# A change to a kernel

A Trainium2 kernel in raw Bass. Each change is traced through the code before it is run; then its result is given, and at the end why.

## The inputs

From the reference program:

~~~python
D_MODEL = 1024
BATCH = 1
SEQ = 256
DEPTH = 2
CTX_LEN = 256
GRID_W = 64
ROPE_BASE = 10000.0
EPS = 1e-6
DA_HEADS = 4
DA_DIM = 64
DA_VDIM = 2 * DA_DIM
Q_BLOCK = 128
SW_HEADS = 8
SW_KV_HEADS = 2
SW_GROUP = SW_HEADS // SW_KV_HEADS
SW_DIM = 64
WINDOW = 128
RT_HEADS = 4
RT_KDIM = 64
RT_VDIM = 128
RT_CHUNK = 128
BRANCH_W = 512
N_BRANCH = 3
SPLIT_SIZES = (
    DA_HEADS * 2 * DA_DIM, DA_HEADS * 2 * DA_DIM, DA_HEADS * DA_VDIM,
    SW_HEADS * SW_DIM, SW_KV_HEADS * SW_DIM, SW_KV_HEADS * SW_DIM,
    RT_HEADS * RT_KDIM, RT_HEADS * RT_KDIM, RT_HEADS * RT_VDIM,
    RT_HEADS * RT_VDIM,
    N_BRANCH * D_MODEL,
)
D_IN = sum(SPLIT_SIZES)
N_EXPERTS = 16
N_GROUPS = 4
EXPERTS_PER_GROUP = N_EXPERTS // N_GROUPS
TOP_K = 2
D_EXPERT = 512
kernel_name = "hybrid_diffusion_trunk_diffattn_swa_retnet_groupmoe"
_drawn_inputs = setup_inputs
def setup_inputs(seed: int = 0) -> dict:
    key = jax.random.key(seed)
    ks = jax.random.split(key, 24)
    nrm = lambda k, shape, s: jax.random.normal(k, shape, jnp.float32) * s
    L, D, E, F = DEPTH, D_MODEL, N_EXPERTS, D_EXPERT
    gamma_logit = jnp.log(2.0 ** (5.0 + jnp.arange(RT_HEADS, dtype=jnp.float32)) - 1.0)
    return {
        "x": nrm(ks[0], (BATCH, SEQ, D), 1.0),
        "c": nrm(ks[1], (BATCH, D), 1.0),
        "ctx": nrm(ks[2], (BATCH, CTX_LEN, D), 1.0),
        "c_ctx": nrm(ks[3], (D,), 1.0),
        "w_ada": nrm(ks[4], (L, D, 6 * D), 0.5 * D ** -0.5),
        "b_ada": nrm(ks[5], (L, 6 * D), 0.01),
        "norm_mix_g": 1.0 + nrm(ks[6], (L, D), 0.05),
        "norm_ffn_g": 1.0 + nrm(ks[7], (L, D), 0.05),
        "w_in": nrm(ks[8], (L, D, D_IN), D ** -0.5),
        "diff_lambda": nrm(ks[9], (L, 4, DA_DIM), 0.1),
        "diff_subln_g": 1.0 + nrm(ks[10], (L, DA_VDIM), 0.05),
        "swa_sink": nrm(ks[11], (L, SW_HEADS), 0.5),
        "ret_decay": gamma_logit + nrm(ks[12], (L, 2, RT_HEADS), 0.1),
        "ret_gn_g": 1.0 + nrm(ks[13], (L, RT_HEADS * RT_VDIM), 0.05),
        "w_branch": nrm(ks[14], (L, N_BRANCH, BRANCH_W, D), BRANCH_W ** -0.5),
        "w_out": nrm(ks[15], (L, D, D), D ** -0.5),
        "router_w": nrm(ks[16], (D, E), D ** -0.5),
        "router_b": nrm(ks[17], (E,), 0.01),
        "w_exp_gate": nrm(ks[18], (L, E, D, F), D ** -0.5),
        "w_exp_up": nrm(ks[19], (L, E, D, F), D ** -0.5),
        "w_exp_down": nrm(ks[20], (L, E, F, D), F ** -0.5),
        "final_g": 1.0 + nrm(ks[21], (D,), 0.05),
    }
def setup_inputs(seed=0):
    import zlib
    import numpy as np
    out = dict(_drawn_inputs(seed))
    spreads = {}
    factors = {'swa_sink': 8.0}
    for name, (base, spread) in spreads.items():
        noise = np.random.default_rng([zlib.crc32(name.encode()), seed]).standard_normal(out[name].shape)
        drawn = base * np.exp(spread * noise) if base else spread * noise
        out[name] = jnp.asarray(drawn.astype(out[name].dtype))
    for name, factor in factors.items():
        out[name] = (out[name] * factor).astype(out[name].dtype)
    return out
~~~

## The kernel

This version passes the check below. Parts that the changes do not touch are left out, as marked.

~~~python
import math
from contextlib import ExitStack
import numpy as np
import concourse.bass as bass
from concourse import mybir
ALU = mybir.AluOpType
ACT = mybir.ActivationFunctionType
AX = mybir.AxisListType
F32 = mybir.dt.float32
BF16 = mybir.dt.bfloat16
I32 = mybir.dt.int32
P = 128
D = 1024
KD = D // P
SEQ = 256
CTX = 256
TOK = CTX + SEQ
NT = TOK // P
XT = CTX // P
DEPTH = 2
GRID_W = 64
EPS = 1e-6
HD = 64
SCALE = HD ** -0.5
DA_H, SW_H, SW_KV, RT_H = 4, 8, 2, 4
WINDOW = P
BW = 512
KB = BW // P
EXPERTS = 16
GROUPS = 4
FE = 512
KF = FE // P
COLS = 256
RING = 6
TILE = KD * COLS
CAPS = ((P,) * 4 + (96,) * 6 + (64,) * 6, (64,) * EXPERTS)
# ... lines 37 to 40 left out
MODS = 6 * KD
# ... lines 42 to 48 stand in the diff
DIRECT = 8
C_ID, C_COS, C_SIN, C_TRI, C_ONE, C_TOK, C_MUP, C_MLO, C_E, C_PRI, C_TIE, C_NUM, C_END = (int(v) for v in np.cumsum(
    [0, P, SEQ, SEQ, P, P, 2 * NT, P, P, EXPERTS, EXPERTS, EXPERTS, P]))
TAB = 384
def shape_constants():
# ... lines 54 to 56 left out
    rows, cols = (t // GRID_W).astype(np.float32), (t % GRID_W).astype(np.float32)
# ... lines 58 to 90 left out
    pieces, at, col = [], 0, 0
# ... lines 92 to 94 left out
        at, col = at + w, col + FE * w // P
    return pieces
def stores(cap):
    return sum(n for _, _, n, _ in token_pieces(cap))
def weight_tiles():
    order, slots, expert_slots = [], [], []
    last, fills = [None] * RING, [0] * RING
    at = 0
    def add(key):
        nonlocal at
        s = at % RING
        fills[s] += 1
        order.append(key)
        slots.append((s, fills[s], last[s]))
        last[s] = key
        at += 1
# ... lines 111 to 135 left out
        at = 2 * first
# ... lines 137 to 140 left out
        self.engine, self.sem, self.n = engine, sem, 0
# ... lines 142 to 145 left out
class Moe:
    def __init__(self, sem, name):
# ... lines 148 to 156 left out
        self.hidT_kept = sem(name + "_hidden_kept")
        self.y_act = sem(name + "_y_kept_act")
        self.y_dve = sem(name + "_y_kept_dve")
        self.rows = sem(name + "_rows_in")
        self.y = sem(name + "_y_out")
class More:
    def __init__(self, sem, name):
        self.go = sem(name + "_go")
        self.idx = sem(name + "_tokens_in")
        self.rows = sem(name + "_rows_in")
        self.weights = sem(name + "_weights_in")
        self.rowsT = sem(name + "_rows_turned")
        self.kept = sem(name + "_rows_kept")
# ... lines 170 to 176 left out
        self.y = sem(name + "_y_out")
def trunk(nc, x, c, ctx, c_ctx, w_ada, b_ada, norm_mix_g, norm_ffn_g, w_in, diff_lambda, diff_subln_g,
# ... lines 179 to 195 left out
    with ExitStack() as stack:
        def sb(name, cols, dt=F32):
            return stack.enter_context(nc.sbuf_tensor(name, [P, cols], dt))
        def sem(name):
            return stack.enter_context(nc.semaphore(name))
        res = sb("residual", NT * D)[:, :].rearrange("p (t d) -> p t d", t=NT)
        hT = sb("hT", KD * TOK)[:, :].rearrange("p (k t) -> p k t", k=KD)
# ... lines 203 to 205 left out
        mods = sb("mods", DEPTH * 2 * 2 * KD)[:, :].rearrange("p (l c m) -> p l c m", l=DEPTH, c=2)
# ... lines 207 to 218 left out
        rstd = sb("rstd", NT)
# ... lines 220 to 236 left out
        top, wsel, dest = small("top", 1), small("wsel", 2), small("dest", 2)
# ... lines 238 to 248 left out
        def region(at, n):
            assert at + n <= ARENA
            return arena[:, at:at + n]
        def chunks(at, k, n=TOK):
            return region(at, k * n).rearrange("p (k t) -> p k t", k=k)
        cqT, ckT, cv, cg = chunks(2048, 2), chunks(3072, 2), chunks(4096, NT, BW), chunks(0, NT, BW)
# ... lines 255 to 259 left out
        bk_raw = region(20992, TOK)
        rope_tmp = chunks(23040, 2, SEQ)
        fin_tmp = [region(14848, BW), None, region(23552, BW)]
# ... lines 263 to 269 stand in the diff
        lam_in = region(0, DEPTH * 4 * HD)
        lam_t = region(512, DEPTH * 2 * HD)
        rows_in = chunks(1024, 2, P)
# ... lines 273 to 280 left out
        f_tok = chunks(19968, NT - XT, D)
        ffn_row = chunks(6144, 4, D)
        h_tok = chunks(10240, NT, D)
# ... lines 284 to 290 stand in the diff
        ident = cst[:, C_ID:C_ID + P]
# ... lines 292 to 299 left out
        PC_SUB, PC_GN = 0, DEPTH
        ps = stack.enter_context(nc.psum_tensor("ps", [P, 8, 512], F32))
# ... lines 302 to 304 left out
        expert_in = [[sem(f"expert_{name}{way}_in") for name in ("gate", "up", "down")] for way in range(2)]
        ada_ready = sem("ada_ready")
        ident_in, cond_in, bias_in = sem("ident_in"), sem("cond_in"), [sem(f"bias{n}_in") for n in range(4)]
# ... lines 308 to 311 left out
        lam_exp, gam_ready = sem("lam_exp"), sem("gam_ready")
# ... lines 313 to 321 stand in the diff
        max_ready, divided = sem("max_ready"), sem("probs_divided")
# ... lines 323 to 328 left out
        g1_in, ffn_in, g2_in, fg_in = sem("g1_rows_in"), sem("ffn_rows_in"), sem("g2_rows_in"), sem("fg_row_in")
# ... lines 330 to 339 left out
        picked = [sem(f"results_of_tile{i}_in") for i in range(NT)]
        x_done, f_ready, out_done = sem("x_done"), sem("final_ready"), sem("out_done")
        y_scaled = sem("y_scaled")
        moe = Moe(sem, "moe")
        more = [More(sem, f"more{l}") for l in range(DEPTH)]
# ... lines 345 to 351 stand in the diff
        def projections(l):
# ... lines 353 to 355 left out
            def turned(col, dst, n, toks, keeper):
                for i in range(n):
                    c = col + P * i
                    out.append((c // COLS, "T", c % COLS, P, dst[:, i, :], toks, keeper))
            def rows(col, dst, width, first, keeper):
                for c in range(col, col + width, COLS):
# ... lines 362 to 370 stand in the diff
            rows(BV, bv, P, 0, "dve")
# ... lines 372 to 375 left out
        jobs = [projections(l) for l in range(DEPTH)]
# ... lines 377 to 379 left out
        n_jobs = [len(js) for js in jobs]
# ... lines 381 to 395 left out
        def released(eng, l, i):
            c = units[l][i][0] == "c"
            eng.wait_ge(c_masked if c else exps_ready, of_kind(l, i, "c" if c else "ab"))
# ... lines 399 to 405 stand in the diff
            stream, at = [], 0.0
            def add(cost, *entry):
                nonlocal at
                stream.append((entry, at))
                at += cost
            def job(i):
                wt, form, _, width, _, tok, _ = jobs[l][i]
# ... lines 413 to 432 stand in the diff
                    for g in range(1, ADA_GROUPS):
# ... lines 434 to 471 left out
            after[nc + nb + na + 1] += [("roots", 0)] + [("norm", 0, t) for t in range(first_tile(l), NT)]
# ... lines 473 to 480 left out
            for entry, t in stream:
                while steps and steps[0][0] <= t:
                    plan.append(steps.pop(0)[1])
                plan.append(entry)
            return plan + [entry for _, entry in steps]
# ... lines 486 to 494 stand in the diff
        def slot(n):
# ... lines 496 to 503 left out
        def arrived(eng, n):
            return eng.wait_ge(slot_in[slots[n][0]], 16 * slots[n][1])
        def multiplied(key):
            kind, l, j = key
# ... lines 508 to 514 stand in the diff
            if kind == "out":
                return wo_ready, 2 * before(nq, l + 1)
            return (moe.gate, moe.up, moe.down)[j], EXPERTS * l + EXPERTS - 1
        def cap_of(l, i):
# ... lines 519 to 524 stand in the diff
            k = KF if j == 2 else KD
# ... lines 526 to 539 left out
        def _(sp):
# ... lines 541 to 577 left out
            for l in range(DEPTH):
                t0 = first_tile(l)
                conds = (0, 1) if t0 == 0 else (1,)
# ... lines 581 to 587 stand in the diff
                for cnd in conds:
                    mod_row(l, cnd, 2, g_row[:, cnd, :], g1_in)
                for cnd in conds:
# ... lines 591 to 673 left out
        def _(pe):
# ... lines 675 to 691 left out
            def mods_turn(l):
                pe.wait_ge(mods_row, ADA_GROUPS * l + 1)
                for q in range(4):
                    last = pe.transpose(ps[:, 7, P * q:P * (q + 1)], mod_rows(l, 0)[:, 0, P * q:P * (q + 1)], ident)
                last.then_inc(mods_turned, 1)
            pe.wait_ge(ident_in, 16)
            pe.wait_ge(cond_in, 32)
            pe.transpose(ps[:, 0, 0:2 * KD], rows_in[0:2 * KD, 0, :], ident[0:2 * KD, 0:2 * KD]).then_inc(cols_turned, 1)
            pe.wait_ge(cond_ready, 1)
            for j in range(DIRECT):
                ada_tile(0, j)
# ... lines 703 to 723 stand in the diff
                    n = banked[l].index(("job", i))
# ... lines 725 to 737 stand in the diff
                def scores(i):
# ... lines 739 to 741 left out
                    if i == 0 or units[l][i - 1][0] != kind:
                        of = made_before(l, kind)
                        pe.wait_ge(proj_act, before(n_act, l) + sum(j[6] != "dve" for j in of))
                        pe.wait_ge(proj_dve, before(n_dve, l) + sum(j[6] == "dve" for j in of))
# ... lines 746 to 827 left out
# ... lines 828 to 834 stand in the diff
                        pe.wait_ge(fin_done, 2 * l + 2)
                        bank = 2 + j
# ... lines 837 to 854 left out
                def branch(v, k):
                    b_n, m = divmod(v - GB * l, KD)
                    n = place[("branch", l, 4 * BRANCH_ORDER[b_n] + m // 2)]
                    if k == 0:
                        if m % 2 == 0:
                            arrived(pe, n)
                        if m == 0 and b_n == 1:
                            pe.wait_ge(o_kept, base + sum(u[0] != "a" for u in units[l]))
# ... lines 863 to 870 left out
# ... lines 871 to 877 stand in the diff
                        unit(*at)
                    elif what == "turn_o":
                        turn_o(*at)
# ... lines 881 to 1040 left out
        def _(act):
# ... lines 1042 to 1053 left out
            for cnd, at in ((1, 0), (0, KD)):
                ins = act.activation(cond[:, :, 1 - cnd], ps[:, 0, at:at + KD], ACT.Silu)
            ins.then_inc(cond_ready, 1)
            sq = 0
            def squares(ready, junk_at, of, to=NT):
                nonlocal sq
                for t in range(of, to):
                    ready(t)
                    if sq:
                        act.wait_ge(sq_ready, sq)
                    act.activation(junk_at, res[:, t, :], ACT.Square, accum_out=ss[:, t:t + 1]).then_inc(sq_ready, 1)
                    sq += 1
                act.wait_ge(sq_ready, sq)
                act.activation(rstd[:, of:to], ss[:, of:to], ACT.Sqrt, bias=eps[:, :], scale=1.0 / D)\
                   .then_inc(std_ready, 1)
# ... lines 1069 to 1074 stand in the diff
                    if l > 0:
# ... lines 1076 to 1093 stand in the diff
                        act.wait_ge(gam_ready, 1)
                    for f in range(2):
                        if h >= 1:
                            act.wait_ge(ret_done, RT_H * l + h)
# ... lines 1098 to 1101 left out
                rope = before(n_rope, l)
                def job(i):
                    nonlocal rope
# ... lines 1105 to 1111 stand in the diff
                        return
                    n = tok.stop - tok.start
                    if rope >= 2:
                        act.wait_ge(rope_done, rope - 1)
                    for half in range(0, P, 2 * HD // 4):
                        other = half + 32 if half % HD == 0 else half - 32
                        act.activation(rope_tmp[half:half + 32, rope % 2, :], bank[other:other + 32, n - SEQ:n], ACT.Copy)
                    act.activation(dst[:, tok], bank[:, 0:n], ACT.Copy).then_inc(proj_act, 1)
                    rope += 1
# ... lines 1121 to 1136 left out
                def keep_turned(i):
# ... lines 1138 to 1143 left out
                    act.activation(probT[:, 0:n], ps[:, 4, 0:n], ACT.Copy).then_inc(pt_act, 1)
# ... lines 1145 to 1147 left out
                def branch_roots(b):
                    act.wait_ge(fin_sq, 2 * l + (1 if b == 2 else 2))
                    a, r = (ssc, rsc) if b == 2 else (ssh, rsh)
                    act.activation(r[:, t0:NT, :], a[:, t0:NT, :], ACT.Sqrt, bias=eps[:, :], scale=1.0 / P)\
# ... lines 1152 to 1158 stand in the diff
                    if b == 2:
                        ins = act.activation(dst, src, ACT.Copy, scale=p_col[:, PC_GN + KB * l + j:PC_GN + KB * l + j + 1])
                    else:
                        ins = act.activation(dst, src, ACT.Copy, scale=p_col[:, PC_SUB + l:PC_SUB + l + 1])
                    ins.then_inc(oT_ready, 1)
                def gate(v):
# ... lines 1165 to 1167 left out
                    act.activation(sig[:, v % 2, P * t0:TOK], ps[:, 0, P * t0:TOK], ACT.Tanh, scale=0.5).then_inc(sig_ready, 1)
# ... lines 1169 to 1174 stand in the diff
                        exps(*at)
                    elif what == "cols":
                        act.wait_ge(cols_turned, 2)
                        act.activation(p_col[:, :], ps[:, 6, 0:NCOL], ACT.Copy).then_inc(cols_kept, 1)
# ... lines 1179 to 1183 left out
                    elif what == "store_mods":
                        store_mods(act, *at)
                        for cap in sorted(set(CAPS[l]) - {P}):
                            slots_of = [s for s in range(EXPERTS) if CAPS[l][s] == cap]
                            rows = y_v[slots_of[0]:slots_of[-1] + 1, cap:P, :].rearrange("e q d -> q e d")
# ... lines 1189 to 1221 left out
                def rows_of_expert(i):
                    act.wait_ge(moe.rowsT, EXPERTS * l + i + 1)
                    keep_rows(cap_of(l, i)).then_inc(moe.rowsT_act, 1)
# ... lines 1225 to 1233 stand in the diff
                    for p, (at, wid, n, _) in enumerate(token_pieces(cap)):
# ... lines 1235 to 1241 stand in the diff
                for i in range(EXPERTS):
                    k, cols = EXPERTS * l + i, FE * cap_of(l, i) // P
# ... lines 1244 to 1246 left out
                    act.activation(silu_e[:, 0:cols], ps[:, 0, 0:cols], ACT.Silu).then_inc(moe.silu, 1)
# ... lines 1248 to 1252 left out
                largest = act.value_load(count_i[0:1, 0:1], min_val=0, max_val=TOK)
                with act.If(largest > MORE):
                    m = more[l]
                    rounds = P * nq[l] // MORE
                    act.wait_ge(moe.y, stored(l, EXPERTS - 1))
                    with act.Fori(0, EXPERTS) as s:
                        with act.Fori(1, rounds) as r:
                            k = s * (rounds - 1) + r
                            act.wait_ge(m.rowsT, k)
                            keep_rows(MORE).then_inc(m.kept, 1)
                            act.wait_ge(m.up, k)
                            act.activation(silu_e[:, 0:256], ps[:, 0, 0:256], ACT.Silu).then_inc(m.silu, 1)
# ... lines 1265 to 1276 stand in the diff
        def _(dve):
# ... lines 1278 to 1315 left out
            def modulation(l, g):
# ... lines 1317 to 1322 left out
                ins = dve.tensor_tensor(row, ps[:, 7, :], row, ALU.add)
                if g != 1:
                    step(ins)
                    part = slice(P // 2, P) if g == 0 else slice(0, P // 2)
                    ins = dve.scalar_tensor_tensor(out=row[part, :], in0=row[part, :], scalar=1.0, in1=gain[part, l, :],
                                                   op0=ALU.add, op1=ALU.mult)
                ins.then_inc(mods_row, 1)
            def keep_mods(l):
# ... lines 1331 to 1356 stand in the diff
                        step(dve.tensor_tensor(ret_t[:, f, :], ret_t[:, f, :], ret_c[:, 2 + f, :], ALU.mult))
                    dve.tensor_tensor(ret_tab[:, h, :, :].rearrange("p j u -> p (j u)"), ret_t[:, 0, :], ret_t[:, 1, :],
                                      ALU.add).then_inc(ret_done, 1)
                def roped(dst, is_bk, n):
# ... lines 1361 to 1364 left out
                    if is_bk:
                        dve.wait_ge(rope_done, n + 1)
                        for kv in range(SW_KV):
                            for half in range(2):
                                ins = dve.tensor_copy(bkT[HD * half:HD * (half + 1), kv, :],
                                                      dst[HD * kv:HD * (kv + 1), :])
                                step(ins) if (kv, half) != (1, 1) else ins.then_inc(bk_done, 1)
                rope = before(n_rope, l)
                def job(i):
                    nonlocal rope
                    wt, form, at, width, dst, tok, keep = jobs[l][i]
                    if keep == "dve":
# ... lines 1377 to 1383 stand in the diff
                        rope += 1
                base = before(n_units, l)
                def maxima(i):
# ... lines 1387 to 1392 left out
                    if kind == "c":
                        if i >= 2:
                            dve.wait_ge(o_ready, g - 1)
                        for j in range(2):
                            for half in range(nk // 256):
                                near, at, cols = (t < XT) == (half == 0), P * (t % XT), slice(256 * half, 256 * (half + 1))
# ... lines 1399 to 1508 left out
                for what, *at in plans[l]:
                    if what == "job" and at[1] == KD - 1:
# ... lines 1511 to 1516 stand in the diff
                        mixers_constants()
                    elif what == "table":
# ... lines 1519 to 1535 left out
                for t in range(t0, NT):
                    cnd = int(t >= XT)
                    for half in range(2):
                        v = 2 * before(nq, l) + 2 * (t - t0) + half
                        cols = slice(512 * half, 512 * (half + 1))
# ... lines 1541 to 1543 left out
                        step(dve.tensor_tensor(mix_tmp[:, cols], ps[:, 4 + half, :], g_row[:, cnd, cols], ALU.mult))
                        dve.tensor_tensor(res[:, t, cols], res[:, t, cols], mix_tmp[:, cols], ALU.add)\
# ... lines 1546 to 1552 stand in the diff
                    step(dve.scalar_tensor_tensor(out=h_tok[:, t, :], in0=res[:, t, :], scalar=rstd[:, t:t + 1],
                                                  in1=ffn_row[:, cnd, :], op0=ALU.mult, op1=ALU.mult))
# ... lines 1555 to 1635 left out
                def rows_of_expert(i):
                    dve.wait_ge(moe.rowsT, EXPERTS * l + i + 1)
                    keep_rows(cap_of(l, i)).then_inc(moe.rowsT_dve, 1)
                def hidden_of_expert(i):
                    dve.wait_ge(moe.hidT, EXPERTS * l + i + 1)
                    keep_hidden(cap_of(l, i)).then_inc(moe.hidT_kept, 1)
                def results_of_expert(i):
                    k, cap = EXPERTS * l + i, cap_of(l, i)
# ... lines 1644 to 1652 stand in the diff
                    if i > 0:
# ... lines 1654 to 1656 left out
                    dve.tensor_tensor(hid_e[:, 0:cols], silu_e[:, 0:cols], ps[:, 1, 0:cols], ALU.mult).then_inc(moe.hid, 1)
# ... lines 1658 to 1664 left out
                with dve.If(largest > MORE):
                    m = more[l]
                    rounds = P * nq[l] // MORE
                    dve.wait_ge(moe.y, stored(l, EXPERTS - 1))
                    with dve.Fori(0, EXPERTS) as s:
                        with dve.Fori(1, rounds) as r:
                            k = s * (rounds - 1) + r
                            dve.wait_ge(m.rowsT, k)
                            keep_rows(MORE).then_inc(m.kept, 1)
# ... lines 1674 to 1676 left out
# ... lines 1677 to 1684 stand in the diff
                    y1, y2 = y_tok[:, i, 0, :], y_tok[:, i, 1, :]
                    step(dve.scalar_tensor_tensor(out=y2, in0=y2, scalar=wsel[:, i, 1:2], in1=y1,
# ... lines 1687 to 1694 stand in the diff
                step(dve.reciprocal(rstd[:, t:t + 1], rstd[:, t:t + 1]))
                dve.scalar_tensor_tensor(out=f_tok[:, t - XT, :], in0=res[:, t, :], scalar=rstd[:, t:t + 1],
                                         in1=fg_row, op0=ALU.mult, op1=ALU.mult).then_inc(f_ready, 1)
        @block.gpsimd
        def _(pool):
# ... lines 1700 to 1719 left out
            for l in range(DEPTH):
# ... lines 1721 to 1730 left out
                pool.wait_ge(listed, 32 * before(nq, l + 1))
# ... lines 1732 to 1734 left out
                for i in range(1, EXPERTS):
                    pool.wait_ge(moe.rowsT, EXPERTS * l + i)
                    pool.sem_inc(pool_step, 1)
                    s = RUN[l][i]
                    gather(idx_all[:, s:s + 1], cap_of(l, i), moe.rows)
                pool.wait_ge(moe.y, stored(l, EXPERTS - 1))
                largest = pool.value_load(count_i[0:1, 0:1], min_val=0, max_val=TOK)
                with pool.If(largest > MORE):
                    m = more[l]
                    rounds = P * nq[l] // MORE
# ... lines 1745 to 1768 left out
def kernel(**inputs):
# ... lines 1770 to 1777 left out
    for name, a in values:
        arrays[f"in_{name}"] = a
        args.append(nc.dram_tensor(f"in_{name}", a.shape, _mybir.dt.from_np(a.dtype), kind="ExternalInput").ap())
# ... lines 1781 to 1784 left out
~~~

## The check

Each version is built for the chip and then run in the instruction-level simulator with its race detector on. The run must end, and the outputs must be finite and agree with the reference within bounds. A version can fail by a data race, a semaphore race, a deadlock, NaN or inf, wrong values, a read of memory that it has not written, or a refusal by the build. The simulator fills memory that was never written with NaN and refuses most reads of bytes that still belong to an earlier tile. The race detector takes semaphore waits and drains, with what follows from them, as order. Queue order serves between TensorE's matmuls and transposes, except in the row-tile case below; on another engine it does not order a compute instruction's write after an earlier compute instruction's read, whatever the distance. It also counts as data races, when nothing orders them, two engines on one PSUM bank and 32-partition quadrant, reads included; two matmuls from different row tiles of one tiling mode into one bank and quadrant; and two Pool instructions in which different Q7 cores both read or both write the same 16 partitions, the cores being counted from each operand's start partition. A wait on an engine's compute instruction covers its earlier compute instructions. Most reads of SBUF or PSUM bytes last written under another tensor's name are refused, padding included.

## Change 1, to the kernel above

~~~diff
--- before.py
+++ after.py
@@ -42,7 +42,8 @@
 AQ, AK, AV, BQ, BK, BV, CQ, CK, CV, CG, GATES = (int(v) for v in np.cumsum(
     [0, 512, 512, 512, 512, 128, 128, 256, 256, 512, 512]))
 W_IN_TILES = GATES // COLS
-IN_ORDER = tuple(range(CQ // COLS, W_IN_TILES)) + tuple(range(BQ // COLS, CQ // COLS)) + tuple(range(BQ // COLS))
+IN_ORDER = (tuple(range(CV // COLS, CG // COLS)) + tuple(range(CQ // COLS, CV // COLS)) + tuple(range(CG // COLS, W_IN_TILES))
+            + tuple(range(BQ // COLS, CQ // COLS)) + tuple(range(BQ // COLS)))
 ADA_GROUPS = 3
 ADA_TILES = ADA_GROUPS * KD
 ADA_W = MODS * P // ADA_GROUPS
@@ -263,7 +264,7 @@
         oT = [chunks(12288, KB), chunks(20992, KB), chunks(2048, KB)]
         yT = [region((4096 if m < 4 else 16896) + TOK * m, TOK) for m in range(KD)]
         sig = chunks(23040, 2, TOK)
-        xn = chunks(18944, NT, D)
+        diag = chunks(1280, NT, P)
         junk = region(14336, 512).bitcast(BF16)
         ret_c = region(15872, 8 * TAB).rearrange("p (a u) -> p a u", a=4)
         ret_t = chunks(18944, 2, 2 * TAB)
@@ -284,7 +285,7 @@
         junk2 = region(17920, 512).bitcast(BF16)
         second_set = [region(20992, 2 * TILE), region(3072, 2 * TILE), region(3072 + 2 * TILE, 2 * TILE)]
         rows_e, rowsT_e = region(0, D), chunks(1024, KD, P)
-        y_e = region(2048, D)
+        y_e, y_odd = region(2048, D), region(11264, D)
         mix_tmp = region(2048, D)
         y_tok = region(3072, 2 * NT * D).rearrange("p (t c d) -> p t c d", t=NT, c=2)
         silu_e, hid_e, hidT_e = region(14336, FE), region(14848, FE), chunks(15360, KF, P)
@@ -313,9 +314,8 @@
         mods_a = sem("mods_a_ready")
         mods_turned, mods_out = sem("mods_turned"), sem("mods_out")
         ret_pow, ret_done = sem("ret_pow"), sem("ret_done")
-        sq_ready, std_ready, xn_ready = sem("sq_ready"), sem("std_ready"), sem("xn_ready")
-        rstd_ready = sem("rstd_ready")
-        xn_turned, h_act, h_dve = sem("xn_turned"), sem("h_kept_act"), sem("h_kept_dve")
+        sq_ready, std_ready, diag_ready = sem("sq_ready"), sem("std_ready"), sem("diag_ready")
+        x_turned, h_act, h_dve = sem("x_turned"), sem("h_kept_act"), sem("h_kept_dve")
         proj_ready, proj_act, proj_dve = sem("proj_ready"), sem("proj_kept_act"), sem("proj_kept_dve")
         rope_done, bk_done = sem("rope_done"), sem("bk_done")
         s_ready, c_masked, exps_ready = sem("scores_ready"), sem("c_masked"), sem("exps_ready")
@@ -345,7 +345,7 @@
         dve_step, pool_step = sem("dve_step"), sem("pool_step")
         nq = [NT - first_tile(l) for l in range(DEPTH)]
         def roots(l, n):
-            return sum(2 + q for q in nq[:l]) + n
+            return sum(NT + q for q in nq[:l]) + n
         rows_of = [1 if first_tile(l) else 2 for l in range(DEPTH)]
         def before(counts, l):
             return sum(counts[:l])
@@ -362,9 +362,11 @@
                     w = min(COLS, width)
                     part = dst[:, :, c - col:c - col + w]
                     out.extend((c // COLS, "tok", c % COLS, w, part, t, keeper) for t in range(first, NT))
+            for t in range(NT):
+                for c in range(CV, CG, COLS):
+                    out.append((c // COLS, "tok", c % COLS, COLS, cv[:, :, c - CV:c - CV + COLS], t, "dve"))
             turned(CQ, cqT, 2, q, "dve")
             turned(CK, ckT, 2, k, "dve")
-            rows(CV, cv, BW, 0, "dve")
             rows(CG, cg, BW, first_tile(l), "silu")
             turned(BQ, bqT, 4, q, "rope")
             out.append((BK // COLS, "T", BK % COLS, P, bk_raw, k, "bk"))
@@ -399,7 +401,6 @@
         def keys(unit):
             return CTX if unit[2] < XT else TOK
         GB = 3 * KD
-        NORM = 2 * KD
         def mixer_plan(l):
             q_cols = TOK - P * first_tile(l)
             us = lambda n: max(n / 512 * 0.858, 0.224)
@@ -413,20 +414,27 @@
                 for k in range(KD):
                     add(us(tok.stop - tok.start if form == "T" else width), "job", i, k)
             begins, ada = {}, iter(range(DIRECT, ADA_TILES))
+            for t in (0, "mods", 1, 2, 3) if l == 0 else (0, 1, 2, 3):
+                if t == "mods":
+                    add(0.45, "mods_turn", 0)
+                    continue
+                add(1.7, "turn_in", t)
+                for i in ((), (0,), (1, 2), (3, 4, 5, 6, 7))[t]:
+                    job(i)
+            if l == 0:
+                add(0.1, "cols")
             for n, wt in enumerate(IN_ORDER):
                 begins[n] = at
-                mine = [i for i, j in enumerate(jobs[l]) if j[0] == wt]
-                if (l, n) == (0, 1):
-                    add(0.1, "cols")
-                if 1 <= n <= RT_H:
-                    add(0, "powers", n - 1)
+                mine = [i for i, j in enumerate(jobs[l]) if j[0] == wt and i >= 2 * NT]
+                if 2 <= n < 2 + RT_H:
+                    add(0, "powers", n - 2)
                 for i in mine:
                     job(i)
                     if n >= W_IN_TILES - 2 and mine.index(i) % 2 == 1:
                         j = 2 * (n - (W_IN_TILES - 2)) + mine.index(i) // 2
                         add(0.45, "turn_o", 2, j)
-                if 1 <= n <= RT_H:
-                    add(0, "table", n - 1)
+                if 2 <= n < 2 + RT_H:
+                    add(0, "table", n - 2)
                 if l == 0:
                     for _ in range(ada_after(n) - ada_after(n - 1)):
                         add(0.858, "ada", 0, next(ada))
@@ -486,9 +494,17 @@
         plans = [mixer_plan(l) for l in range(DEPTH)]
         banked = [[("job", e[1]) if e[0] == "job" else ("turn_o", e[2]) for e in plan
                    if (e[0] == "job" and e[2] == 0) or e[:2] == ("turn_o", 2)] for plan in plans]
+        def bank_of(l, n):
+            if n < 2 * NT:
+                return ((0, 1, 6), (0, 1, 6, 7))[l][n % (3 + l)]
+            return n % 2
         def kept(l, n):
             what, i = banked[l][n]
             return (oT_ready, 2 * KB * l + i + 1) if what == "turn_o" else kept_by(l, i)
+        def kept_ahead(eng, l, n):
+            same = [m for m in range(n) if bank_of(l, m) == bank_of(l, n)]
+            if same:
+                eng.wait_ge(*kept(l, same[-1]))
         def made_before(l, kind):
             end = {"c": IN_ORDER.index(BQ // COLS), "b": IN_ORDER.index(0), "a": W_IN_TILES}[kind]
             return [j for j in jobs[l] if IN_ORDER.index(j[0]) < end]
@@ -508,7 +524,7 @@
             if kind == "ada":
                 return ada_ready, ADA_TILES * l + j + 1
             if kind == "in":
-                return proj_ready, before(n_jobs, l) + sum(IN_ORDER.index(job[0]) <= IN_ORDER.index(j) for job in jobs[l])
+                return proj_ready, before(n_jobs, l) + max(i for i, job in enumerate(jobs[l]) if job[0] == j) + 1
             if kind in ("gate", "branch"):
                 return (gate_ready if kind == "gate" else br_ready,
                         GB * l + KD * BRANCH_ORDER.index(j // 4) + 2 * (j % 4) + 2)
@@ -519,6 +535,8 @@
             return CAPS[l][RUN[l][i]]
         def stored(l, i):
             return 16 * (sum(stores(c) for m in range(l) for c in CAPS[m]) + sum(stores(cap_of(l, m)) for m in range(i + 1)))
+        def y_of(i):
+            return y_odd if i % 2 else y_e
         def in_two_banks(l, i):
             return sum(c > 64 for m in range(l) for c in CAPS[m]) + sum(cap_of(l, m) > 64 for m in range(i + 1))
         def expert_weights(l, i, j):
@@ -581,7 +599,7 @@
                 while order[n] != ("out", l, 0):
                     load(n)
                     n += 1
-                    if n == DIRECT + 1:
+                    if n == DIRECT + 2:
                         late_params()
                 sp.wait_ge(oT_ready, 2 * KB * (l + 1))
                 sp.wait_ge(mods_out, 64 * (l + 1))
@@ -703,21 +721,16 @@
             for l in range(DEPTH):
                 t0 = first_tile(l)
                 lo = t0 * P
-                for u in range(NORM):
-                    cnd, k = divmod(u, KD)
-                    if k == 0:
-                        pe.wait_ge(xn_ready, NT * l + 2 * cnd + 2)
-                    if u == 4 and l == 0:
-                        mods_turn(0)
-                    if u >= 4:
-                        v = NORM * l + u - 4
-                        pe.wait_ge(h_act if v % 2 else h_dve, v // 2 + 1)
-                    for i in range(2):
-                        last = pe.transpose(ps[:, u % 4, P * i:P * (i + 1)],
-                                            xn[:, 2 * cnd + i, P * k:P * (k + 1)], ident)
-                    last.then_inc(xn_turned, 1)
-                pe.wait_ge(h_act, KD * (l + 1))
-                pe.wait_ge(h_dve, KD * (l + 1))
+                def turn_in(t):
+                    pe.wait_ge(diag_ready, NT * l + t + 1)
+                    if t >= 2:
+                        pe.wait_ge(h_act, NT * l + t - 1)
+                        pe.wait_ge(h_dve, NT * l + t - 1)
+                    for k in range(KD):
+                        last = pe.matmul(ps[:, 2 + 2 * (t % 2) + k // 4, P * (k % 4):P * (k % 4 + 1)],
+                                         res[:, t, P * k:P * (k + 1)], diag[:, t, :], start=True, stop=True)
+                        if k % 4 == 3:
+                            last.then_inc(x_turned, 1)
                 base = before(n_units, l)
                 def job(i, k):
                     wt, form, at, width, dst, tok, keep = jobs[l][i]
@@ -725,13 +738,16 @@
                     w = kview(place[("in", l, wt)])
                     if k == 0:
                         arrived(pe, place[("in", l, wt)])
-                        if n >= 2:
-                            pe.wait_ge(*kept(l, n - 2))
+                        kept_ahead(pe, l, n)
+                        if i < 2 * NT:
+                            pe.wait_ge(h_act, NT * l + tok + 1)
+                            pe.wait_ge(h_dve, NT * l + tok + 1)
+                    bank = bank_of(l, n)
                     if form == "T":
-                        last = pe.matmul(ps[:, n % 2, 0:tok.stop - tok.start], w[:, k, at:at + width], hT[:, k, tok],
+                        last = pe.matmul(ps[:, bank, 0:tok.stop - tok.start], w[:, k, at:at + width], hT[:, k, tok],
                                          start=(k == 0), stop=(k == KD - 1))
                     else:
-                        last = pe.matmul(ps[:, n % 2, 0:width], hT[:, k, P * tok:P * (tok + 1)], w[:, k, at:at + width],
+                        last = pe.matmul(ps[:, bank, 0:width], hT[:, k, P * tok:P * (tok + 1)], w[:, k, at:at + width],
                                          start=(k == 0), stop=(k == KD - 1))
                     if k == KD - 1:
                         last.then_inc(proj_ready, 1)
@@ -828,7 +844,7 @@
                 def turn_o(b, j):
                     if b == 2:
                         n = banked[l].index(("turn_o", j))
-                        pe.wait_ge(*kept(l, n - 2))
+                        kept_ahead(pe, l, n)
                         pe.wait_ge(fin_done, 2 * l + 1)
                         bank = n % 2
                     else:
@@ -871,7 +887,10 @@
                 for what, *at in plans[l]:
                     if what == "job":
                         job(*at)
+                    elif what == "turn_in":
+                        turn_in(*at)
                     elif what == "cols":
+                        pe.wait_ge(proj_dve, 6)
                         pe.wait_ge(param_in, 16 * PARAMS)
                         pe.transpose(ps[:, 6, 0:NCOL], rows_in[0:NCOL, 1, :], ident[0:NCOL, 0:NCOL]).then_inc(cols_turned, 1)
                     elif what == "unit":
@@ -1069,6 +1088,9 @@
             act.wait_ge(eps_set, 1)
             def tile_done(l, i):
                 act.wait_ge(x_done, before(nq, l) + i + 1)
+            def scale_first(l, i):
+                act.wait_ge(picked[i], 32 * (l + 1))
+                act.activation(y_tok[:, i, 0, :], y_tok[:, i, 0, :], ACT.Copy, scale=wsel[:, i, 0:1]).then_inc(y_scaled, 1)
             for l in range(DEPTH):
                 t0 = first_tile(l)
                 def ready(t):
@@ -1076,18 +1098,30 @@
                         tile_done(l - 1, t - first_tile(l - 1))
                     elif t in (0, XT):
                         act.wait_ge(x_in if t else ctx_in, 16)
-                for cnd in range(2):
-                    squares(ready, junk, XT * cnd, XT * (cnd + 1))
-                    act.wait_ge(rstd_ready, 2 * l + cnd + 1)
-                    for t in range(XT * cnd, XT * (cnd + 1)):
-                        act.activation(xn[:, t, :], res[:, t, :], ACT.Copy, scale=rstd[:, t:t + 1]).then_inc(xn_ready, 1)
-                act.wait_ge(mods_a, l + 1)
-                for u in range(1, NORM, 2):
-                    cnd, k = divmod(u, KD)
-                    act.wait_ge(xn_turned, NORM * l + u + 1)
-                    act.activation(hT[:, k, 2 * P * cnd:2 * P * (cnd + 1)], ps[:, u % 4, 0:2 * P], ACT.Identity,
-                                   bias=mods[:, l, cnd, k:k + 1], scale=mods[:, l, cnd, KD + k:KD + k + 1])\
-                       .then_inc(h_act, 1)
+                def keep_in(t):
+                    cnd = t // XT
+                    act.wait_ge(mods_a, l + 1)
+                    act.wait_ge(x_turned, 2 * (NT * l + t + 1))
+                    for k in range(4, KD):
+                        ins = act.activation(hT[:, k, P * t:P * (t + 1)], ps[:, 3 + 2 * (t % 2), P * (k - 4):P * (k - 3)],
+                                             ACT.Identity, bias=mods[:, l, cnd, k:k + 1],
+                                             scale=mods[:, l, cnd, KD + k:KD + k + 1])
+                    ins.then_inc(h_act, 1)
+                if l == 0:
+                    for t in range(NT):
+                        squares(ready, junk, t, t + 1)
+                else:
+                    scale_first(l - 1, 0)
+                    scale_first(l - 1, 1)
+                    squares(ready, junk, 0, 1)
+                    scale_first(l - 1, 2)
+                    scale_first(l - 1, 3)
+                    keep_in(0)
+                    squares(ready, junk, 1, 2)
+                    squares(ready, junk, 2, 3)
+                    keep_in(1)
+                    keep_in(2)
+                    squares(ready, junk, 3, 4)
                 def powers(h):
                     if h == 0:
                         act.wait_ge(ret_in, 16 * (l + 1))
@@ -1105,7 +1139,7 @@
                     wt, form, at, width, dst, tok, keep = jobs[l][i]
                     if keep == "dve":
                         return
-                    bank = ps[:, banked[l].index(("job", i)) % 2, :]
+                    bank = ps[:, bank_of(l, banked[l].index(("job", i))), :]
                     act.wait_ge(proj_ready, before(n_jobs, l) + i + 1)
                     if keep == "silu":
                         act.activation(dst[:, tok, :], bank[:, 0:width], ACT.Silu).then_inc(proj_act, 1)
@@ -1152,7 +1186,7 @@
                        .then_inc(fin_std, 1)
                 def keep_o(b, j):
                     act.wait_ge(o_turned, 2 * KB * l + KB * (b == 0) + j + 1)
-                    bank = banked[l].index(("turn_o", j)) % 2 if b == 2 else 2 + j
+                    bank = bank_of(l, banked[l].index(("turn_o", j))) if b == 2 else 2 + j
                     src, dst = ps[:, bank, P * t0:TOK], oT[b][:, j, P * t0:TOK]
                     if (l, b, j) == (0, 2, 0):
                         act.wait_ge(cols_scaled, 1)
@@ -1169,6 +1203,8 @@
                 for what, *at in plans[l]:
                     if what == "job" and at[1] == KD - 1:
                         job(at[0])
+                    elif what == "turn_in" and (l == 0 or at[0] == NT - 1):
+                        keep_in(*at)
                     elif what == "unit":
                         unit(*at)
                     elif what == "exps":
@@ -1225,9 +1261,9 @@
                 def results_of_expert(i):
                     k, cap = EXPERTS * l + i, cap_of(l, i)
                     act.wait_ge(moe.down, k + 1)
-                    if k > 0:
-                        act.wait_ge(moe.y, stored(l, i - 1))
-                    act.activation(y_e[:, 0:512], ps[:, 5, :], ACT.Copy).then_inc(moe.y_act, 1)
+                    if k > 1:
+                        act.wait_ge(moe.y, stored(l, i - 2))
+                    act.activation(y_of(i)[:, 0:512], ps[:, 5, :], ACT.Copy).then_inc(moe.y_act, 1)
                     act.wait_ge(moe.y_act, k + 1)
                     if cap > 64:
                         act.wait_ge(moe.y_dve, in_two_banks(l, i))
@@ -1235,7 +1271,7 @@
                         cols = D // n
                         for part in range(n):
                             act.dma_start(y_v[RUN[l][i], at:at + wid, cols * part:cols * (part + 1)],
-                                          y_e[wid * part:wid * (part + 1), 512 * p:512 * p + cols]).then_inc(moe.y, 16)
+                                          y_of(i)[wid * part:wid * (part + 1), 512 * p:512 * p + cols]).then_inc(moe.y, 16)
                 if l + 1 < DEPTH:
                     act.wait_ge(mods_out, 64 * (l + 2))
                 rows_of_expert(0)
@@ -1265,12 +1301,10 @@
                             act.wait_ge(m.down, k)
                             act.activation(y_e[:, 0:512], ps[:, 5, :], ACT.Copy).then_inc(m.y_kept, 1)
                             act.wait_ge(m.y, k * 32)
-                for n in range(nq[l]):
-                    act.wait_ge(picked[n], 32 * (l + 1))
-                    act.activation(y_tok[:, n, 0, :], y_tok[:, n, 0, :], ACT.Copy, scale=wsel[:, n, 0:1])\
-                       .then_inc(y_scaled, 1)
             def ready(t):
                 tile_done(DEPTH - 1, t - XT)
+            for i in range(nq[DEPTH - 1]):
+                scale_first(DEPTH - 1, i)
             for t in range(XT, NT):
                 squares(ready, junk2, t, t + 1)
         @block.vector
@@ -1331,26 +1365,26 @@
                 dve.wait_ge(mods_turned, l + 1)
                 dve.tensor_copy(mods[:, l, :, :].rearrange("p r (c q) -> p r c q", c=4),
                                 ps[:, 7, :].rearrange("p (q c r) -> p r c q", q=4, c=4)[:, 0:2, :, :]).then_inc(mods_a, 1)
-            def inverse_roots(l, cnd):
-                dve.wait_ge(std_ready, roots(l, cnd + 1))
-                part = rstd[:, XT * cnd:XT * (cnd + 1)]
-                dve.reciprocal(part, part).then_inc(rstd_ready, 1)
+            def diagonal(l, t):
+                dve.wait_ge(std_ready, roots(l, t + 1))
+                step(dve.reciprocal(rstd[:, t:t + 1], rstd[:, t:t + 1]))
+                dve.tensor_scalar(diag[:, t, :], ident, rstd[:, t:t + 1], None, ALU.mult).then_inc(diag_ready, 1)
+            def keep_in(l, t):
+                cnd = t // XT
+                dve.wait_ge(x_turned, 2 * (NT * l + t) + 1)
+                for k in range(4):
+                    ins = dve.tensor_scalar(hT[:, k, P * t:P * (t + 1)], ps[:, 2 + 2 * (t % 2), P * k:P * (k + 1)],
+                                            mods[:, l, cnd, KD + k:KD + k + 1], mods[:, l, cnd, k:k + 1], ALU.mult, ALU.add)
+                ins.then_inc(h_dve, 1)
             for l in range(DEPTH):
                 t0 = first_tile(l)
                 lo = P * t0
                 if l == 0:
-                    inverse_roots(0, 0)
-                inverse_roots(l, 1)
-                if l == 0:
+                    for t in range(NT):
+                        diagonal(0, t)
                     modulation(0, 0)
                     keep_mods(0)
-                dve.wait_ge(mods_a, l + 1)
-                for u in range(0, NORM, 2):
-                    cnd, k = divmod(u, KD)
-                    dve.wait_ge(xn_turned, NORM * l + u + 1)
-                    dve.tensor_scalar(hT[:, k, 2 * P * cnd:2 * P * (cnd + 1)], ps[:, u % 4, 0:2 * P],
-                                      mods[:, l, cnd, KD + k:KD + k + 1], mods[:, l, cnd, k:k + 1], ALU.mult, ALU.add)\
-                       .then_inc(h_dve, 1)
+                    dve.wait_ge(mods_a, 1)
                 def table(h):
                     dve.wait_ge(ret_pow, 2 * (RT_H * l + h + 1))
                     for f in range(2):
@@ -1377,7 +1411,7 @@
                         dve.wait_ge(proj_ready, before(n_jobs, l) + i + 1)
                         out_ap = dst[:, tok] if form == "T" else dst[:, tok, 0:width]
                         n = width if form == "tok" else tok.stop - tok.start
-                        dve.tensor_copy(out_ap, ps[:, banked[l].index(("job", i)) % 2, 0:n]).then_inc(proj_dve, 1)
+                        dve.tensor_copy(out_ap, ps[:, bank_of(l, banked[l].index(("job", i))), 0:n]).then_inc(proj_dve, 1)
                     elif keep != "silu":
                         dve.wait_ge(*kept_by(l, i))
                         roped(dst, keep == "bk", rope)
@@ -1511,6 +1545,8 @@
                         job(at[0])
                     elif what == "unit":
                         unit(*at)
+                    elif what == "turn_in" and (l == 0 or at[0] == NT - 1):
+                        keep_in(l, *at)
                     elif what == "divide":
                         after_exps(*at)
                     elif what == "cols":
@@ -1546,7 +1582,7 @@
                            .then_inc(x_mixed, 1)
                     if t > t0:
                         keep_h2(t - 1)
-                    dve.wait_ge(std_ready, roots(l, 2 + t - t0 + 1))
+                    dve.wait_ge(std_ready, roots(l, NT + t - t0 + 1))
                     step(dve.reciprocal(rstd[:, t:t + 1], rstd[:, t:t + 1]))
                     if t == t0:
                         dve.wait_ge(ffn_in, 32 * before(rows_of, l + 1))
@@ -1644,9 +1680,9 @@
                     if cap > 64:
                         cols = 512 if cap == P else D // 4
                         dve.wait_ge(moe.down, k + 1)
-                        if k > 0:
-                            dve.wait_ge(moe.y, stored(l, i - 1))
-                        dve.tensor_copy(y_e[:, 512:512 + cols], ps[:, 6, 0:cols]).then_inc(moe.y_dve, 1)
+                        if k > 1:
+                            dve.wait_ge(moe.y, stored(l, i - 2))
+                        dve.tensor_copy(y_of(i)[:, 512:512 + cols], ps[:, 6, 0:cols]).then_inc(moe.y_dve, 1)
                 rows_of_expert(0)
                 for i in range(EXPERTS):
                     k, cols = EXPERTS * l + i, FE * cap_of(l, i) // P
@@ -1677,8 +1713,7 @@
                             dve.wait_ge(m.hidT, k)
                             keep_hidden(MORE).then_inc(m.hidT_kept, 1)
                             dve.wait_ge(m.y, k * 32)
-                dve.wait_ge(g2_in, 16 * before(rows_of, l + 1))
-                for i in range(n):
+                def combine(i):
                     t, cnd = t0 + i, int(t0 + i >= XT)
                     dve.wait_ge(picked[i], 32 * (l + 1))
                     dve.wait_ge(y_scaled, before(nq, l) + i + 1)
@@ -1687,8 +1722,23 @@
                                                   op0=ALU.mult, op1=ALU.add))
                     step(dve.tensor_tensor(y2, y2, g2_row[:, cnd, :], ALU.mult))
                     dve.tensor_tensor(res[:, t, :], res[:, t, :], y2, ALU.add).then_inc(x_done, 1)
-                    if l + 1 < DEPTH and i == XT:
-                        inverse_roots(l + 1, 0)
+                dve.wait_ge(g2_in, 16 * before(rows_of, l + 1))
+                if l + 1 < DEPTH:
+                    dve.wait_ge(mods_a, l + 2)
+                    combine(0)
+                    diagonal(l + 1, 0)
+                    combine(1)
+                    keep_in(l + 1, 0)
+                    diagonal(l + 1, 1)
+                    combine(2)
+                    keep_in(l + 1, 1)
+                    diagonal(l + 1, 2)
+                    combine(3)
+                    keep_in(l + 1, 2)
+                    diagonal(l + 1, 3)
+                else:
+                    for i in range(n):
+                        combine(i)
             dve.wait_ge(fg_in, 16)
             for t in range(XT, NT):
                 dve.wait_ge(std_ready, roots(DEPTH, t - XT + 1))
~~~

### Trace

1. Hunks in order.
 - `IN_ORDER` now starts with the CV tiles.
 - `xn` goes; `diag` takes arena 1280..1792.
 - `y_odd` takes arena 11264..12288.
 - Semaphores `xn_ready`, `rstd_ready` and `xn_turned` go; `diag_ready` and `x_turned` come.
 - `roots` counts NT per layer instead of 2.
 - CV jobs move first, two per token tile.
 - The plan gains `turn_in` and `mods_turn`; `powers`/`table` shift by one tile.
 - `bank_of` and `kept_ahead` replace `n % 2` and `n - 2`.
 - The "in" release uses the largest job index; `late_params` moves to `DIRECT + 2`.
 - PE turns and scales by a matmul with `diag`, into banks 2..5.
 - ACT and DVE `keep_in` fill hT.
 - Expert results alternate between `y_e` and `y_odd`, with waits on `stored(l, i - 2)`.
 - The combine at the end of layer 0 is interleaved with layer 1's norm.

2. Tile numbers: CQ=2304, CK=2560, CV=2816, CG=3328, GATES=3840, so `IN_ORDER` is 11,12,9,10,13,14,6,7,8,0..5. Jobs 0..7 alternate tiles 11 and 12 over tokens 0..3. Release of tile 11 is at job 6, count 7, and of tile 12 at count 8. PE runs jobs 0; 1,2; 3..7, and later tiles filter `i >= 2 * NT`, so each job runs once and in index order. The `late_params` load follows order entry 9. `weight_tiles` and `ada_after` are left out, so ada placement among the loads cannot be checked further.

3. Is the matmul right? `res[:, t, ...]` is stationary, `diag` moving; the product is `res.T @ diag`, the turned tile with each token column scaled by its rstd. Both operands are SBUF fp32 and 128 columns fit a bank. Four `start=True` groups in one bank do not accumulate further, so clearing bits harms nothing. `diagonal` steps the reciprocal before the `tensor_scalar` that reads it.

4. Banks of `turn_in`: t=0 uses 2,3; t=1 uses 4,5; t=2 reuses 2,3 after `h_act` and `h_dve` reach 1; t=3 reuses 4,5 after 2. DVE reads the even bank after `2 * (NT * l + t) + 1`, when PE has passed to the odd one; ACT waits for both halves. No shared bank remains.

5. Job banks, layer 0: 0,1,6,0,1,6,0,1, then n=8 on 0 waiting for job 6. Bank 6 is next written by the `cols` transpose; `pe.wait_ge(proj_dve, 6)` covers jobs 0..5, thus jobs 2 and 5. In layer 1 they are 0,1,6,7 twice; n=8 waits for job 4, n=9 for job 5. Bank 7's modulation traffic for layer 1 ends before the experts, since ACT waits `mods_out, 64 * (l + 2)`. How DVE's plan treats a `mods_turn` entry is in lines left out.

6. Does the interleave at the layer boundary lock? The root counts: layer 0 gives 4 + 4 = 8, so `diagonal(1, 0)` waits for 9, the first layer 1 root, which ACT makes after `x_done` 1 from `combine(0)`. ACT scales tiles 2,3, then `keep_in(0)` waits for `x_turned` 10, which PE gives after `diag_ready` 5. DVE does `combine(1)`, then `keep_in(1, 0)` at 9. `diagonal(1, 1)` waits for 10, from ACT's squares of tile 1, which follow `keep_in(0)`. PE's `turn_in(2)` needs `h` at 5 and `diag_ready` 7; DVE's `diagonal(1, 2)` needs root 11, which ACT makes before its `keep_in(1)`. The last, root 12, follows `keep_in(2)`, which needs only `turn_in(2)`. Everything advances. The final roots start at 8 + 6 = 14, as `roots(DEPTH, ...)` says.

7. Arena of `diag`: 1280 begins where `rows_in` ends. cg (0..2048) covers it, but its Silu writes wait for `proj_ready` of jobs that PE runs after `turn_in(3)`. In layer 1 it covers part of `rowsT_e` (1024..2048); the DVE write follows `picked`, itself after all expert stores, hence after PE's last read. The cv writes over `y_tok` follow `x_done` through squares, root and `diag_ready`, so the combine's reads are ordered.

8. Arena of `y_odd`: 11264..12288 lies just past `y_tok` and `second_set` (both end at 11264) and on `h_tok[:, 1, :]`. Its first write is at expert 1, after gathered rows came back and were multiplied. The lines that store h and wait for it are left out; nothing printed shows an open read.

9. The stores of results. ACT issues, per expert, DMAs each with `.then_inc(moe.y, 16)`. The buffer guard was `stored(l, i - 1)`, everything issued so far. It is now `if k > 1: act.wait_ge(moe.y, stored(l, i - 2))`. Trips in layer 0:
 - Expert 0: no wait, fills `y_e`, issues `stores(cap)` DMAs, s0 in number.
 - Expert 1: k=1, no wait, fills `y_odd`, issues its s1 DMAs on the same semaphore while expert 0's may be in flight.
 - Expert 2: waits for 16·s0, then overwrites `y_e`.

10. Can expert 1's increments meet expert 2's wait? The semaphore holds increments from both experts, up to 16·(s0 + s1). The Trainium skill's DMA page (Bandwidth & Descriptors) says completion is not FIFO per issuing engine, and that two DMAs in flight on one semaphore let a wait for the earlier pass on the later one's engine completions. So 16·s0 can be reached with part of expert 0's read of `y_e` outstanding.

11. Does another wait close it? Before expert 1's DMAs, ACT waits in `results_of_expert` only on `moe.down`, `moe.y_act` and, for a large cap, `moe.y_dve`: compute counts, none from a store. DVE's guard of `y_of(i)[:, 512:...]` uses the same partial count. Pool waits on `moe.y` only after the last expert. Middle trip i=7: it waits for experts 0..5 with expert 6 in flight, the same ambiguity. Layer 1, i=0: `range(-1)` is empty, so the wait is layer 0's full total, sound. Last trip i=15 has it again. Nothing separates the two parities.

12. Weighing. The interleave, banks and arena of the norm rewrite hold on the printed lines. The shared `moe.y` with two experts' stores outstanding does not: from expert 2 of layer 0 the wait can be met by different increments, and overwriting `y_e` under an unfinished store follows from it. The ambiguous wait itself is met first, so a semaphore race is the forecast; a data race on `y_e` is the alternative naming.

Verdict before the run: it fails with a semaphore race (chance of passing: 13 in 100).

### Result

The version failed with a semaphore race.

~~~text
SemaphoreRace: Activation (I-8072) waits for semaphore $219 moe_y_out >= 16, which can be met by Activation (I-8054) (incremented it to 16) and also by Activation (I-8064) (incremented it to 32): on hardware the wait may pass after either.
~~~

## Trying a fix

Steps 9 to 11 found it: I-8072 is ACT's wait at expert 2, count 16 for expert 0's store I-8054; expert 1's store I-8064 raises the same `moe_y_out` to 32. Expert i's stores must follow completion of expert i-1's; this also protects DVE's wait.

~~~diff
--- before.py
+++ after.py
@@ -1268,4 +1268,6 @@
                     if cap > 64:
                         act.wait_ge(moe.y_dve, in_two_banks(l, i))
+                    if k > 0:
+                        act.wait_ge(moe.y, stored(l, i - 1))
                     for p, (at, wid, n, _) in enumerate(token_pieces(cap)):
                         cols = D // n
~~~

Each expert's increments now follow a wait for all earlier ones, so neither the ACT nor the DVE wait for `stored(l, i - 2)` can be met by them out of turn. Both buffers stay: filling still precedes the new wait, and the totals of `moe.y` are unchanged. That wait needs only stores already issued, so it adds no deadlock. The remaining risk is the layer boundary and the `y_odd` arena, which the first fault may have hidden. Chance of passing: 77 in 100.

The patched version passed the check.

The run confirms that the added wait removes the race, and that the first fault hid no second one that the check finds; the patched version was not run on a chip. It cures the fault with more order than needed: the stores of two experts are never in flight together, an overlap that the change allowed. The "must" in the try is therefore too strict. With a semaphore for each of the two buffers, expert i's stores would follow the wait for expert i-2's on the same semaphore, and the overlap could stay; Pool and the other waits for the full total would then need both counts. Filling one buffer during the other's store remains. Within a layer, from expert 1 on, ACT's own guard `stored(l, i - 2)` is now redundant, because the new wait of the expert before has already passed that count. DVE's guard is the only printed wait on `moe.y` before DVE's own fill.

## Why change 1 failed

A wait for a count is sound when each increment that it does not count is ordered after the wait, or after the increments that it does count. The DMA page of the Trainium skill supplies the other half: completion is not FIFO per issuing engine. Before the change, `stored(l, i - 1)` under `if k > 0` covered all stores issued so far. A chip could be harmed: `y_e` may be overwritten while a store still reads it.

The trace in hindsight. The forecast was right, and steps 9 to 11 decided it. One side remark is false: step 8's "`second_set` (both end at 11264)" holds only for that list's last region, 7168 + 4096 = 11264; its first, `region(20992, 2 * TILE)`, ends at 25088, and its second at 7168. Step 8's ordering against `h_tok` and step 2's ada placement rested on left-out lines. The patched version keeps `y_odd` and the norm rewrite and passes, which settles those doubts for the simulator.

To carry over. When a result buffer is doubled so that a second round of DMA stores may be in flight, check that a wait for the earlier round's count cannot be met by the later round's increments on the same semaphore.
